# A change to a kernel

A Trainium2 kernel in Tile. Each change is traced through the code before it is run; then its result is given, and at the end why.

## The inputs

From the reference program:

~~~python
D_MODEL = 1024
BATCH = 1
SEQ = 128
DEPTH = 1
DEC_BATCH = 1
DEC_SEQ = 512
PAST_LEN = 128
GRID_W = 64
N_MIXERS = 2
BRANCH_WIDTH = D_MODEL
N_FOURIER_GROUPS = 4
HEAD_DIM = 64
N_HEADS = BRANCH_WIDTH // HEAD_DIM
N_KV_HEADS = 4
GQA_GROUP = N_HEADS // N_KV_HEADS
KV_WIDTH = N_KV_HEADS * HEAD_DIM
WINDOW = 128
BLOCK = 128
ROPE_THETA = 10000.0
EPS = 1e-6
NEG_INF = -1e30
kernel_name = "hybrid_fnet_swa_dit_step"
_drawn_inputs = setup_inputs
def setup_inputs(seed: int = 0) -> dict:
    key = jax.random.key(seed)
    ks = jax.random.split(key, 24)
    f32 = jnp.float32
    D, E = D_MODEL, BRANCH_WIDTH
    nrm = lambda k, shape, s: jax.random.normal(k, shape, f32) * s
    return {
        "x_prompt": nrm(ks[0], (BATCH, SEQ, D), 1.0),
        "x_sample": nrm(ks[1], (DEC_BATCH, DEC_SEQ, D), 1.0),
        "cache_k_l1": nrm(ks[2], (DEC_BATCH, PAST_LEN, N_KV_HEADS, HEAD_DIM), 1.0),
        "cache_v_l1": nrm(ks[3], (DEC_BATCH, PAST_LEN, N_KV_HEADS, HEAD_DIM), 1.0),
        "c": nrm(ks[4], (DEC_BATCH, D), 1.0),
        "c_ctx": nrm(ks[5], (D,), 1.0),
        "norm_w_l0": 1.0 + nrm(ks[6], (D,), 0.02),
        "w_mod_l0": nrm(ks[7], (D, 3 * D), 0.5 * D ** -0.5),
        "b_mod_l0": nrm(ks[8], (3 * D,), 0.02),
        "w_in_l0": nrm(ks[9], (D, 2 * E), D ** -0.5),
        "w_out_l0": nrm(ks[10], (E, D), E ** -0.5),
        "norm_w_l1": 1.0 + nrm(ks[11], (D,), 0.02),
        "w_mod_l1": nrm(ks[12], (D, 3 * D), 0.5 * D ** -0.5),
        "b_mod_l1": nrm(ks[13], (3 * D,), 0.02),
        "w_in_l1": nrm(ks[14], (D, 2 * E + 2 * KV_WIDTH), D ** -0.5),
        "q_norm_w_l1": 1.0 + nrm(ks[15], (HEAD_DIM,), 0.02),
        "k_norm_w_l1": 1.0 + nrm(ks[16], (HEAD_DIM,), 0.02),
        "sink_l1": nrm(ks[17], (N_HEADS,), 0.5),
        "w_out_l1": nrm(ks[18], (E, D), E ** -0.5),
    }
def setup_inputs(seed=0):
    import zlib
    import numpy as np
    out = dict(_drawn_inputs(seed))
    spreads = {}
    factors = {'norm_w_l0': 8.0, 'b_mod_l0': 4.866}
    for name, (base, spread) in spreads.items():
        noise = np.random.default_rng([zlib.crc32(name.encode()), seed]).standard_normal(out[name].shape)
        drawn = base * np.exp(spread * noise) if base else spread * noise
        out[name] = __import__('jax').numpy.asarray(drawn.astype(out[name].dtype))
    for name, factor in factors.items():
        out[name] = (out[name] * factor).astype(out[name].dtype)
    return out
~~~

## The kernel

This version passes the check below. Lines that stand in the diff are not repeated here, as marked.

~~~python
from contextlib import ExitStack
import numpy as np
import concourse.bass as bass
import concourse.tile as tile
from concourse import mybir
from concourse._compat import with_exitstack
F32 = mybir.dt.float32
F32R = mybir.dt.float32r
F16 = mybir.dt.float16
AF = mybir.ActivationFunctionType
ALU = mybir.AluOpType
PSUM = bass.MemoryType.PSUM
P = 128
D = 1024
SL = 512
SC = 128
T = SL + SC
KT = D // P
G = 4
EPS = 1e-6
X_BITS = 8
T_BITS = 23
DESCALE = 2.0 ** -(X_BITS + T_BITS)
BINS = np.concatenate([4 * np.arange(64), 4 * np.arange(64) + 2, 2 * np.arange(128) + 1])
ORDER_L = np.concatenate([BINS, [256], 512 - BINS[1:]])
ORDER_C = np.concatenate([np.arange(64), [64], 128 - np.arange(1, 64)])
ORDER_K = np.concatenate([np.arange(128), [128], 256 - np.arange(1, 128)])
ORDER_E = np.concatenate([256 * g + ORDER_K for g in range(G)])
C_EE, C_EO, C_O0, C_O1, C_CT = 0, 128, 256, 512, 768
# ... lines 30 to 37 stand in the diff
        return np.cos(ang), np.sin(ang)
    s = np.arange(128)
    out = np.zeros((P, C_SEQ))
    c, q = cs(4 * np.arange(64), s, 512)
    q[:, 0] = np.where(s % 2 == 0, 1.0, -1.0)
    out[:, C_EE : C_EE + 128] = np.concatenate([c, q], 1)
    c, q = cs(4 * np.arange(64) + 2, s, 512)
    out[:, C_EO : C_EO + 128] = np.concatenate([c, q], 1)
    for base, at in ((0, C_O0), (128, C_O1)):
        c, q = cs(2 * np.arange(128) + 1, s + base, 512)
        out[:, at : at + 256] = np.concatenate([c, q], 1)
    out *= 2.0**T_BITS / np.sqrt(512 * 256.0)
# ... lines 50 to 56 stand in the diff
    for j in range(2):
        c = 128 * j + np.arange(128)
        ang = 2 * np.pi * ((c[:, None] * k[None, :]) % 256) / 256
        out[:, C_COS + 128 * j : C_COS + 128 * (j + 1)] = np.cos(ang)
        out[:, C_SIN + 128 * j : C_SIN + 128 * (j + 1)] = -np.sin(ang)
    out[:, C_ALT] = np.where(np.arange(128) % 2 == 0, 1.0, -1.0)
    return out.astype(np.float32)
def misc_tables():
# ... lines 65 to 71 stand in the diff
    out[:, C_KV + 1] = 128 / np.sqrt(128 * 256.0)
    return out.astype(np.float32)
# ... lines 74 to 278 stand in the diff
        n = 0
# ... lines 280 to 307 stand in the diff
        nc.vector.tensor_copy(y2[:, 257:512], y1[:, 1:256])
        nc.scalar.copy(y2[0:1, 0:257], pe[0:1, 0:257])
        nc.scalar.copy(y2[0:1, 257:512], pe[0:1, 1:256])
    def channel_context():
# ... lines 312 to 461 stand in the diff
    col = lambda v: f(v).reshape(KT, P).T
    b = f(b_mod)
# ... lines 464 to 472 stand in the diff
                [col(f(c)[0]), col(c_ctx), col(norm_w), col(b[:D]), col(b[D : 2 * D]), col(b[2 * D :])],
                1,
            )
# ... lines 476 to 486 stand in the diff
def kernel(
    x_prompt, x_sample, c, c_ctx, norm_w_l0, w_mod_l0, b_mod_l0, w_in_l0, w_out_l0, **unused
):
    import concourse.bacc as bacc
    from concourse.bass_utils import run_bass_kernel_spmd as run
    arrays = layout(
        x_prompt, x_sample, c, c_ctx, norm_w_l0, w_mod_l0, b_mod_l0, w_in_l0, w_out_l0
    )
    nc = bacc.Bacc("TRN2", target_bir_lowering=False, num_devices=1)
    args, maps = {}, {}
    for name, v in arrays.items():
        maps[f"in_{name}"] = v
        args[name] = nc.dram_tensor(
            f"in_{name}", v.shape, mybir.dt.from_np(v.dtype), kind="ExternalInput"
        ).ap()
    args["out_l"] = nc.dram_tensor("out_l", (D, SL), F32, kind="ExternalOutput").ap()
    args["out_c"] = nc.dram_tensor("out_c", (SC, D), F32, kind="ExternalOutput").ap()
    with tile.TileContext(nc) as tc:
        fourier_step(tc, args)
    r = run(nc, [maps], core_ids=[0]).results[0]
    y_sample = np.empty((1, SL, D), np.float32)
    y_sample[0, ORDER_L] = r["out_l"].T
    y_prompt = np.empty((1, SC, D), np.float32)
    y_prompt[0, ORDER_C] = r["out_c"]
    return y_prompt, y_sample, None, None
~~~

## The check

Each version is built for the chip and then run in the instruction-level simulator with its race detector on. The run must end, and the outputs must be finite and agree with the reference within bounds. A version can fail by a data race, a semaphore race, a deadlock, NaN or inf, wrong values, a read of memory that it has not written, or a refusal by the build. The simulator fills memory that was never written with NaN and refuses most reads of bytes that still belong to an earlier tile. Tile gives a tile its slot at its first write; tiles of one tag take their slots in the order in which the code first writes them, while other ready work may be reordered; a deadlock over slots is found when the kernel is built. The race detector takes semaphore waits and drains, with what follows from them, as order. Queue order serves between TensorE's matmuls and transposes, except in the row-tile case below; on another engine it does not order a compute instruction's write after an earlier compute instruction's read, whatever the distance. It also counts as data races, when nothing orders them, two engines on one PSUM bank and 32-partition quadrant, reads included; two matmuls from different row tiles of one tiling mode into one bank and quadrant; and two Pool instructions in which different Q7 cores both read or both write the same 16 partitions, the cores being counted from each operand's start partition. A wait on an engine's compute instruction covers its earlier compute instructions. Most reads of SBUF or PSUM bytes last written under another tensor's name are refused, padding included.

## Change 1, to the kernel above

~~~diff
--- before.py
+++ after.py
@@ -30,8 +30,8 @@
 C_SEQ = 896
 C_COS, C_SIN, C_ALT = 0, 256, 512
 C_CH = 640
-C_ID, C_SELB, C_SEL, C_KV = 0, 128, 256, 258
-C_MISC = 260
+C_ID, C_SEL, C_KV = 0, 128, 130
+C_MISC = 132
 def seq_tables():
     def cs(bins, rows, n):
         ang = 2 * np.pi * ((rows[:, None] * bins[None, :]) % n) / n
@@ -50,7 +50,7 @@
     c, q = cs(np.arange(64), ORDER_C, 128)
     q[:, 0] = np.where(ORDER_C % 2 == 0, 1.0, -1.0)
     out[:, C_CT : C_CT + 128] = np.concatenate([c, q], 1) * (2.0**T_BITS / np.sqrt(128 * 256.0))
-    return out.astype(np.float32)
+    return out
 def channel_tables():
     out = np.zeros((P, C_CH))
     k = np.arange(128)
@@ -65,7 +65,6 @@
     out = np.zeros((P, C_MISC))
     out[:, C_ID : C_ID + 128] = np.eye(128)
     for j in range(4):
-        out[32 * j + 1, C_SELB : C_SELB + 128] = 1.0
         out[32 * j, C_SEL] = 1.0
         out[32 * j + 1, C_SEL + 1] = 1.0
     out[:, C_KV] = 512 / np.sqrt(512 * 256.0)
@@ -74,205 +73,251 @@
 @with_exitstack
 def fourier_step(ctx: ExitStack, tc: tile.TileContext, a):
     nc = tc.nc
+    ctx.enter_context(tc.manual_schedule())
     const = ctx.enter_context(tc.tile_pool(name="const", bufs=1))
     xpool = ctx.enter_context(tc.tile_pool(name="xpool", bufs=KT))
-    ypool = ctx.enter_context(tc.tile_pool(name="ypool", bufs=1))
-    upool = ctx.enter_context(tc.tile_pool(name="upool", bufs=8))
-    wpool = ctx.enter_context(tc.tile_pool(name="wpool", bufs=4))
-    mpool = ctx.enter_context(tc.tile_pool(name="mpool", bufs=3))
+    wpool = ctx.enter_context(tc.tile_pool(name="wpool", bufs=5))
+    mpool = ctx.enter_context(tc.tile_pool(name="mpool", bufs=4))
     tmp = ctx.enter_context(tc.tile_pool(name="tmp", bufs=2))
-    ps = ctx.enter_context(tc.tile_pool(name="ps", bufs=8, space=PSUM))
-    def bank(name):
-        return ps.tile([P, 512], F32, tag="bank", name=name)
+    acc_ps = ctx.enter_context(tc.tile_pool(name="acc_ps", bufs=1, space=PSUM))
+    side_ps = ctx.enter_context(tc.tile_pool(name="side_ps", bufs=3, space=PSUM))
     p1_cm = tc.tile_pool(name="p1", bufs=1)
     p1 = p1_cm.__enter__()
+    def bank(name):
+        return side_ps.tile([P, 512], F32, tag="side", name=name)
     small = const.tile([P, 6 * KT], F32, name="small")
     misc = const.tile([P, C_MISC], F32, name="misc")
     nc.scalar.dma_start(small, a["small"])
-    seq = p1.tile([P, C_SEQ], F32, name="seq")
-    xn = {}
-    for i in (0, 2, 1, 3):
-        xn[i] = p1.tile([P, D], F32, name=f"xn{i}")
-        nc.sync.dma_start(xn[i], a["x_nat"][i])
-    nc.sync.dma_start(seq, a["seq"])
-    xn[4] = p1.tile([P, D], F32, name="xn4")
-    nc.sync.dma_start(xn[4], a["x_nat"][4])
     nc.scalar.dma_start(misc, a["misc"])
     ident = misc[:, C_ID : C_ID + 128]
     sel = misc[:, C_SEL : C_SEL + 2]
+    H = D // 2
+    xn = [p1.tile([P, D], F32, name=f"xn{i}") for i in range(5)]
+    for i in (0, 2, 1):
+        nc.sync.dma_start(xn[i], a["x_nat"][i])
+    for h in range(2):
+        nc.sync.dma_start(xn[3][:, H * h : H * h + H], a["x_nat"][3][:, H * h : H * h + H])
+    wm = {}
+    def load_mod(k):
+        for q in range(2):
+            wm[k, q] = mpool.tile([P, 4, 256], F32, name=f"wm{k}_{q}", tag="wm")
+            nc.sync.dma_start(wm[k, q], a["w_mod"][k, :, 4 * q : 4 * q + 4, :])
+    load_mod(0)
+    seq_h = const.tile([P, C_SEQ], F16, name="seq_h")
+    seq_l = const.tile([P, C_SEQ], F16, name="seq_l")
+    nc.sync.dma_start(seq_h, a["seq_h"])
+    nc.sync.dma_start(seq_l, a["seq_l"])
+    raw, wsplit = {}, {}
+    def load_piece(n):
+        if n < 48:
+            c, k = divmod(n, KT)
+            src = a["w_in"][c, k] if c < 4 else a["w_out"][c - 4, k]
+            raw[n] = wpool.tile([P, 512], F32, name=f"ws{n}", tag="ws")
+            nc.sync.dma_start(raw[n], src)
+    def split_piece(n):
+        if n < 48:
+            t = raw.pop(n)
+            hi = wpool.tile([P, 512], F32R, name=f"wh{n}", tag="wh")
+            lo = wpool.tile([P, 512], F32R, name=f"wl{n}", tag="wl")
+            nc.scalar.copy(hi, t)
+            nc.vector.tensor_tensor(lo, t, hi, op=ALU.subtract)
+            wsplit[n] = (hi, lo)
+    load_piece(0)
+    load_mod(1)
+    load_piece(1)
+    nc.sync.dma_start(xn[4], a["x_nat"][4])
+    load_piece(2)
+    mhalf = const.tile([P, 1], F32, name="mhalf")
+    warm = const.tile([P, 1], F32, name="warm")
     cs = const.tile([P, KT, 32], F32, name="cs")
+    b_zero = const.tile([P, 2, 257], F32, name="b_zero")
+    bc_zero = const.tile([P, G, 65], F32, name="bc_zero")
+    nc.gpsimd.memset(mhalf, -0.5)
+    nc.scalar.activation(warm, mhalf, AF.Silu)
     nc.gpsimd.memset(cs, 0.0)
+    nc.gpsimd.memset(b_zero, 0.0)
+    nc.gpsimd.memset(bc_zero, 0.0)
     for j in range(2):
         nc.scalar.activation(cs[:, :, j], small[:, j * KT : (j + 1) * KT], AF.Silu)
     nw = small[:, 2 * KT : 3 * KT]
     b_shift = small[:, 3 * KT : 4 * KT]
-    b_gate = small[:, 5 * KT : 6 * KT]
     b_scale = const.tile([P, KT], F32, name="b_scale")
+    nw2 = const.tile([P, KT], F32, name="nw2")
     nc.gpsimd.tensor_scalar(b_scale, small[:, 4 * KT : 5 * KT], 1.0, None, ALU.add)
-    seq_h = const.tile([P, C_SEQ], F16, name="seq_h")
-    seq_l = const.tile([P, C_SEQ], F16, name="seq_l")
-    nc.scalar.copy(seq_h, seq)
-    nc.vector.tensor_tensor(seq_l, seq, seq_h, op=ALU.subtract)
-    ss = const.tile([P, 5], F32, name="ss")
+    nc.gpsimd.tensor_scalar(nw2, nw, DESCALE, None, ALU.mult)
+    ss = const.tile([P, 6], F32, name="ss")
     r256 = const.tile([P, 5], F32, name="r256")
-    mhalf = const.tile([P, 1], F32, name="mhalf")
-    nc.gpsimd.memset(mhalf, -0.5)
-    for i in (0, 2, 1, 3, 4):
+    c1, c0 = 2.0 ** (-2 * X_BITS) / D, EPS * 2.0 ** (-2 * X_BITS)
+    def square(i, cols, at):
         junk = p1.tile([P, D], mybir.dt.bfloat16, name="junk")
-        nc.scalar.activation(junk, xn[i], AF.Square, accum_out=ss[:, i : i + 1])
+        nc.scalar.activation(junk[:, cols], xn[i][:, cols], AF.Square, accum_out=ss[:, at : at + 1])
+    def rms(i, at, plus=None):
         v = tmp.tile([P, 1], F32, name="v")
         nc.gpsimd.tensor_scalar(
-            v, ss[:, i : i + 1], 2.0 ** (-2 * X_BITS) / D, EPS * 2.0 ** (-2 * X_BITS),
-            ALU.mult, ALU.add,
+            v, ss[:, at : at + 1], c1, c0 if plus is None else plus, ALU.mult, ALU.add
         )
-        nc.gpsimd.tensor_tensor(r256[:, i : i + 1], v, mhalf, op=ALU.pow)
-    H = D // 2
-    fold = {}
-    for h in range(2):
-        cols = slice(H * h, H * (h + 1))
-        x = [xn[i][:, cols] for i in range(5)]
-        r = [r256[:, i : i + 1] for i in range(5)]
-        b, s = [], []
-        for i in range(2):
-            y = p1.tile([P, H], F32, name=f"y{i}")
-            nc.scalar.activation(y, x[i + 2], AF.Identity, scale=r[i + 2])
-            bb = p1.tile([P, H], F32, name=f"b{i}")
-            nc.vector.scalar_tensor_tensor(bb, x[i], r[i], y, ALU.mult, ALU.subtract)
-            nc.vector.scalar_tensor_tensor(y, x[i], r[i], y, ALU.mult, ALU.add)
-            b.append(bb)
-            s.append(y)
-        aa = p1.tile([P, H], F32, name="aa")
-        ab = p1.tile([P, H], F32, name="ab")
-        nc.vector.tensor_tensor(aa, s[0], s[1], op=ALU.add)
-        nc.vector.tensor_tensor(ab, s[0], s[1], op=ALU.subtract)
-        for name, t in (("aa", aa), ("ab", ab), ("b0", b[0]), ("b1", b[1])):
-            hi = p1.tile([P, H], F16, name=f"{name}_h{h}")
-            lo = p1.tile([P, H], F16, name=f"{name}_l{h}")
-            nc.scalar.copy(hi, t)
-            nc.vector.tensor_tensor(lo, t, hi, op=ALU.subtract)
-            fold[name, h] = (hi, lo)
-        hi = p1.tile([P, H], F16, name=f"c_h{h}")
-        lo = p1.tile([P, H], F16, name=f"c_l{h}")
-        nc.scalar.activation(hi, x[4], AF.Identity, scale=r[4])
-        nc.vector.scalar_tensor_tensor(lo, x[4], r[4], hi, ALU.mult, ALU.subtract)
-        fold["c", h] = (hi, lo)
-    def modulate(blk, out):
-        pm = bank(f"pm{blk}")
-        wm = []
-        for q in range(2):
-            t = mpool.tile([P, 4, 256], F32, name="wm", tag="wm")
-            nc.sync.dma_start(t, a["w_mod"][blk, :, 4 * q : 4 * q + 4, :])
-            wm.append(t)
-        for ko in range(KT):
-            j = ko % 4
-            nc.tensor.matmul(
-                pm[32 * j : 32 * j + 32, 0:256], cs[:, ko, :], wm[ko // 4][:, j, :],
-                start=ko < 4, stop=ko >= 4,
-            )
-        part = tmp.tile([P, 256], F32, name="part")
-        nc.vector.tensor_copy(part, pm[:, 0:256])
-        for j in range(2):
-            nc.tensor.matmul(
-                pm[:, 256 + 2 * j : 258 + 2 * j], part[:, 128 * j : 128 * j + 128], sel,
-                start=True, stop=True,
-            )
-        out(pm[:, 256:260], part)
-    am = const.tile([P, KT, 2], F32, name="am")
+        if i is not None:
+            nc.gpsimd.tensor_tensor(r256[:, i : i + 1], v, mhalf, op=ALU.pow)
+        return v
+    fold = {
+        n: [p1.tile([P, D], F16, name=f"{n}_{q}") for q in "hl"] for n in ("aa", "ab", "b0", "b1", "c")
+    }
+    part = {n: p1.tile([P, H], F32, name=n) for n in ("y0", "y1", "b0", "b1", "s0", "s1", "aa", "ab")}
+    def at_half(c0, c1):
+        return slice(c0 % H, c0 % H + c1 - c0)
+    def fold_pair(i, c0, c1, early=False):
+        to, of = at_half(c0, c1), slice(c0, c1)
+        y, b, s = (part[n][:, to] for n in (f"y{i}", f"b{i}", f"s{i}"))
+        r = r256[:, i : i + 1]
+        r2 = r256[:, i + 2 : i + 3]
+        if early:
+            nc.vector.tensor_scalar(y, xn[i + 2][:, of], r2, None, ALU.mult)
+        else:
+            nc.scalar.activation(y, xn[i + 2][:, of], AF.Identity, scale=r2)
+        nc.vector.scalar_tensor_tensor(s, xn[i][:, of], r, y, ALU.mult, ALU.add)
+        nc.vector.scalar_tensor_tensor(b, xn[i][:, of], r, y, ALU.mult, ALU.subtract)
+    def fold_split(n, c0, c1):
+        to, of = at_half(c0, c1), slice(c0, c1)
+        hi, lo = fold[n]
+        nc.scalar.copy(hi[:, of], part[n][:, to])
+        nc.vector.tensor_tensor(lo[:, of], part[n][:, to], hi[:, of], op=ALU.subtract)
+    def fold_ctx(c0, c1):
+        hi, lo = (x[:, c0:c1] for x in fold["c"])
+        r = r256[:, 4:5]
+        nc.scalar.activation(hi, xn[4][:, c0:c1], AF.Identity, scale=r)
+        nc.vector.scalar_tensor_tensor(lo, xn[4][:, c0:c1], r, hi, ALU.mult, ALU.subtract)
+    def fold_rest(c0, c1):
+        to = at_half(c0, c1)
+        s0, s1, aa, ab = (part[n][:, to] for n in ("s0", "s1", "aa", "ab"))
+        nc.vector.tensor_tensor(aa, s0, s1, op=ALU.add)
+        nc.vector.tensor_tensor(ab, s0, s1, op=ALU.subtract)
+        for n in ("b0", "b1", "aa", "ab"):
+            fold_split(n, c0, c1)
     sh = const.tile([P, KT, 2], F32, name="sh")
     a2 = const.tile([P, KT, 2], F32, name="a2")
     a8 = const.tile([P, KT, 2], F32, name="a8")
     sh2 = const.tile([P, KT, 2], F32, name="sh2")
+    mods = {}
+    def modulate(k):
+        pm = bank(f"pm{k}")
+        for ko in range(KT):
+            j = ko % 4
+            nc.tensor.matmul(
+                pm[32 * j : 32 * j + 32, 0:256], cs[:, ko, :], wm[k, ko // 4][:, j, :],
+                start=ko < 4, stop=ko >= 4,
+            )
+        t = tmp.tile([P, 256], F32, name="part")
+        nc.scalar.copy(t, pm[:, 0:256])
+        mods[k] = (pm, t)
     def scale_shift(k):
-        def out(m, part):
-            nc.vector.tensor_scalar(
-                am[:, k, :], m[:, 0:2], b_scale[:, k : k + 1], nw[:, k : k + 1],
-                ALU.add, ALU.mult,
-            )
-            nc.vector.tensor_scalar(
-                sh[:, k, :], m[:, 2:4], b_shift[:, k : k + 1], None, ALU.add
-            )
-            nc.gpsimd.tensor_scalar(a2[:, k, :], am[:, k, :], DESCALE, None, ALU.mult)
-            nc.gpsimd.tensor_scalar(a8[:, k, :], am[:, k, :], 2.0**-X_BITS, None, ALU.mult)
-            nc.gpsimd.tensor_tensor(
-                sh2[:, k, :], sh[:, k, :], misc[:, C_KV : C_KV + 2], op=ALU.mult
-            )
-        return out
-    gate = const.tile([P, KT, 2], F32, name="gate")
-    def piece(src, name):
-        t = wpool.tile([P, 512], F32, name=f"{name}_s", tag="ws", bufs=3)
-        nc.sync.dma_start(t, src)
-        hi = wpool.tile([P, 512], F32R, name=f"{name}_h", tag="wh")
-        lo = wpool.tile([P, 512], F32R, name=f"{name}_l", tag="wl")
-        nc.scalar.copy(hi, t)
-        nc.vector.tensor_tensor(lo, t, hi, op=ALU.subtract)
-        return hi, lo
-    def products(acc, accc, w, act, k):
-        (wh, wl), (xh, xl) = w, act
-        three = ((wh, xh), (wh, xl), (wl, xh))
-        for f in range(4):
-            for n, (w_, x_) in enumerate(three):
-                nc.tensor.matmul(
-                    acc[f], w_[:, 128 * f : 128 * f + 128], x_[:, 0:SL],
-                    start=k == 0 and n == 0, stop=k == KT - 1 and n == 2,
-                )
-        for n, (w_, x_) in enumerate(three):
+        pm, t = mods.pop(k)
+        m = pm[:, 256:260]
+        for j in range(2):
             nc.tensor.matmul(
-                accc, x_[:, SL:T], w_, start=k == 0 and n == 0, stop=k == KT - 1 and n == 2
-            )
-    xs = [None] * KT
-    ctx_ps = [None, None]
-    def sequence(k):
-        h, kk = k // 4, slice(128 * (k % 4), 128 * (k % 4) + 128)
-        pl = bank(f"pl{k}")
-        view = pl.rearrange("p (q n) -> p q n", q=2)
-        jobs = [
-            ("aa", C_EE, view[:, :, 0:64], 128, True, True),
-            ("ab", C_EO, view[:, :, 64:128], 128, True, True),
-            ("b0", C_O0, view[:, :, 128:256], 256, True, False),
-            ("b1", C_O1, view[:, :, 128:256], 256, False, True),
-        ]
-        if k % 4 == 0:
-            ctx_ps[h] = bank(f"pc{h}")
-        pc = ctx_ps[h][:, kk]
-        jobs.append(("c", C_CT, pc, 128, True, True))
+                m[:, 2 * j : 2 * j + 2], t[:, 128 * j : 128 * j + 128], sel, start=True, stop=True
+            )
+        nc.vector.tensor_scalar(
+            a2[:, k, :], m[:, 0:2], b_scale[:, k : k + 1], nw2[:, k : k + 1], ALU.add, ALU.mult
+        )
+        nc.vector.tensor_scalar(sh[:, k, :], m[:, 2:4], b_shift[:, k : k + 1], None, ALU.add)
+        nc.vector.scalar_tensor_tensor(
+            sh2[:, k, :], m[:, 2:4], b_shift[:, k : k + 1], misc[:, C_KV : C_KV + 2], ALU.add, ALU.mult
+        )
+    xs, seqs = {}, {}
+    ctx_ps = {}
+    def seq_products(k, jobs):
+        kk = slice(P * k, P * k + P)
         for name, at, out, width, first, last in jobs:
-            hi, lo = fold[name, h]
+            hi, lo = fold[name]
             tb = slice(at, at + width)
             for n, (x_, t_) in enumerate(((hi, seq_h), (hi, seq_l), (lo, seq_h))):
                 nc.tensor.matmul(
-                    out, x_[:, kk], t_[:, tb],
-                    start=first and n == 0, stop=last and n == 2,
+                    out, x_[:, kk], t_[:, tb], start=first and n == 0, stop=last and n == 2
                 )
+    def sequence(k):
+        pl = bank(f"pl{k}")
+        view = pl.rearrange("p (q n) -> p q n", q=2)
+        seq_products(
+            k,
+            [
+                ("b0", C_O0, view[:, :, 128:256], 256, True, False),
+                ("b1", C_O1, view[:, :, 128:256], 256, False, True),
+                ("aa", C_EE, view[:, :, 0:64], 128, True, True),
+                ("ab", C_EO, view[:, :, 64:128], 128, True, True),
+            ],
+        )
+        seqs[k] = pl
+    def evacuate(k):
         xh = xpool.tile([P, T], F32R, name=f"xh{k}", tag="ah")
         xl = xpool.tile([P, T], F32R, name=f"xl{k}", tag="al")
-        for j, (src, cols) in enumerate(((pl, slice(0, SL)), (pc, slice(SL, T)))):
-            s = a2[:, k, j : j + 1]
-            x0 = tmp.tile([P, 1], F32, name="x0")
-            nc.vector.tensor_scalar(x0, src[:, 0:1], s, sh2[:, k, j : j + 1], ALU.mult, ALU.add)
-            nc.scalar.activation(xh[:, cols], src, AF.Identity, scale=s)
-            nc.vector.scalar_tensor_tensor(xl[:, cols], src, s, xh[:, cols], ALU.mult, ALU.subtract)
-            c0 = cols.start
-            nc.gpsimd.tensor_copy(xh[:, c0 : c0 + 1], x0)
-            nc.gpsimd.tensor_tensor(xl[:, c0 : c0 + 1], x0, xh[:, c0 : c0 + 1], op=ALU.subtract)
         xs[k] = (xh, xl)
-    cht = {}
-    def channel_consts():
-        ch = p1.tile([P, C_CH], F32, name="ch")
-        nc.scalar.dma_start(ch, a["ch"])
-        hi = const.tile([P, C_CH], F32R, name="ch_h")
-        lo = const.tile([P, C_SIN + 256], F32R, name="ch_l")
-        nc.scalar.copy(hi, ch)
-        nc.vector.tensor_tensor(lo, ch[:, 0:512], hi[:, 0:512], op=ALU.subtract)
-        cht["h"], cht["l"] = hi, lo
-    y_l = [ypool.tile([P, SL], F32, name=f"yl{e}") for e in range(KT)]
-    y_c = ypool.tile([P, KT, SC], F32, name="yc")
-    uc_h = ypool.tile([P, KT, SC], F32R, name="uc_h")
-    uc_l = ypool.tile([P, KT, SC], F32R, name="uc_l")
+        modulated(k, 0, seqs.pop(k), 0)
+    def sequence_ctx(k):
+        pc = bank(f"pc{k}")
+        seq_products(k, [("c", C_CT, pc[:, 0:128], 128, True, True)])
+        modulated(k, 1, pc[:, 0:128], SL)
+    def modulated(k, j, src, c0):
+        xh, xl = xs[k]
+        c1 = c0 + src.shape[-1]
+        s = a2[:, k, j : j + 1]
+        x0 = tmp.tile([P, 1], F32, name="x0")
+        nc.vector.tensor_scalar(x0, src[:, 0:1], s, sh2[:, k, j : j + 1], ALU.mult, ALU.add)
+        rest = slice(c0 + 1, c1)
+        nc.scalar.activation(xh[:, rest], src[:, 1:], AF.Identity, scale=s)
+        nc.vector.scalar_tensor_tensor(
+            xl[:, rest], src[:, 1:], s, xh[:, rest], ALU.mult, ALU.subtract
+        )
+        nc.gpsimd.tensor_copy(xh[:, c0 : c0 + 1], x0)
+        nc.gpsimd.tensor_tensor(xl[:, c0 : c0 + 1], x0, xh[:, c0 : c0 + 1], op=ALU.subtract)
+    accs = {}
+    def chunk(c):
+        if c not in accs:
+            accs[c] = [acc_ps.tile([P, 512], F32, name=f"acc{c}_{f}", tag=f"acc{f}") for f in range(5)]
+            if c == 5:
+                accs[c].append(bank("acc5_5"))
+        return accs[c]
+    def three(n, act):
+        (wh, wl), (xh, xl) = wsplit[n], act
+        return ((wh, xh), (wl, xh), (wh, xl))
+    def product(n, f, act, cols=slice(0, SL)):
+        c, k = divmod(n, KT)
+        acc = chunk(c)[f][:, cols] if cols.start == 0 else chunk(c)[5][:, cols]
+        for i, (w_, x_) in enumerate(three(n, act)):
+            nc.tensor.matmul(
+                acc, w_[:, P * f : P * f + P], x_[:, cols],
+                start=k == 0 and i == 0, stop=k == KT - 1 and i == 2,
+            )
+    def product_ctx(n, act):
+        c, k = divmod(n, KT)
+        acc = chunk(c)[4]
+        for i, (w_, x_) in enumerate(three(n, act)):
+            nc.tensor.matmul(
+                acc, x_[:, SL:T], w_, start=k == 0 and i == 0, stop=k == KT - 1 and i == 2
+            )
+    ch_h = const.tile([P, C_CH], F32R, name="ch_h")
+    ch_l = const.tile([P, C_SIN + 256], F32R, name="ch_l")
+    chs = {}
+    def load_channel_tables():
+        chs["raw"] = p1.tile([P, C_CH], F32, name="ch")
+        nc.sync.dma_start(chs["raw"], a["ch"])
+    def split_channel_tables():
+        t = chs.pop("raw")
+        nc.scalar.copy(ch_h, t)
+        nc.vector.tensor_tensor(ch_l, t[:, 0:512], ch_h[:, 0:512], op=ALU.subtract)
+    late = {}
+    def open_late():
+        p1_cm.__exit__(None, None, None)
+        p2 = ctx.enter_context(tc.tile_pool(name="p2", bufs=KT))
+        late["xt"] = late["u"] = p2
+        late["yl"] = [p2.tile([P, SL], F32, name=f"yl{e}", tag="y") for e in range(KT)]
+        late["yc"] = p2.tile([P, KT, SC], F32, name="yc", bufs=1)
+        late["uch"] = p2.tile([P, KT, SC], F32R, name="uc_h", bufs=1)
+        late["ucl"] = p2.tile([P, KT, SC], F32R, name="uc_l", bufs=1)
     def three_by_two(out, at, uh, ul):
         n = 0
         for j in range(2):
             tb = slice(at + 128 * j, at + 128 * j + 128)
-            for t_, u_ in ((cht["h"], uh), (cht["h"], ul), (cht["l"], uh)):
+            for t_, u_ in ((ch_h, uh), (ch_h, ul), (ch_l, uh)):
                 nc.tensor.matmul(out, t_[:, tb], u_[j], start=n == 0, stop=n == 5)
                 n += 1
     def alternate(out, uh, ul):
@@ -280,28 +325,28 @@
         for j in range(2):
             for u_ in (uh, ul):
                 nc.tensor.matmul(
-                    out, cht["h"][:, C_ALT : C_ALT + 128], u_[j], start=n == 0, stop=n == 3
+                    out, ch_h[:, C_ALT : C_ALT + 128], u_[j], start=n == 0, stop=n == 3
                 )
                 n += 1
-    def split_bank(src, name):
-        hi = upool.tile([P, SL], F32R, name=f"{name}_h", tag="u")
-        lo = upool.tile([P, SL], F32R, name=f"{name}_l", tag="u")
-        nc.scalar.copy(hi, src)
-        nc.vector.tensor_tensor(lo, src, hi, op=ALU.subtract)
-        return hi, lo
-    b_zero = const.tile([P, 2, 257], F32, name="b_zero")
-    bc_zero = const.tile([P, G, 65], F32, name="bc_zero")
-    nc.gpsimd.memset(b_zero, 0.0)
-    nc.gpsimd.memset(bc_zero, 0.0)
-    def channel_latent(g, u):
+    us = {}
+    def split_u(c):
+        for f in range(4):
+            src = accs[c][f]
+            hi = late["u"].tile([P, SL], F32R, name=f"uh{c}_{f}", tag="u")
+            lo = late["u"].tile([P, SL], F32R, name=f"ul{c}_{f}", tag="u")
+            nc.scalar.copy(hi, src)
+            nc.vector.tensor_tensor(lo, src, hi, op=ALU.subtract)
+            us[4 * c + f] = (hi, lo)
+    def channel_latent(g):
         pa, pb, pe = bank(f"pa{g}"), bank(f"pb{g}"), bank(f"pe{g}")
+        u = [us.pop(2 * g), us.pop(2 * g + 1)]
         uh, ul = [x[0] for x in u], [x[1] for x in u]
         three_by_two(pb[:, 0:256], C_SIN, [x[:, 256:512] for x in uh], [x[:, 256:512] for x in ul])
         three_by_two(pa[:, 0:258], C_COS, [x[:, 0:258] for x in uh], [x[:, 0:258] for x in ul])
         alternate(pe[:, 0:258], [x[:, 0:258] for x in uh], [x[:, 0:258] for x in ul])
         bs = b_zero[:, g % 2, :]
         nc.scalar.copy(bs[:, 1:256], pb[:, 1:256])
-        y1, y2 = y_l[2 * g], y_l[2 * g + 1]
+        y1, y2 = late["yl"][2 * g], late["yl"][2 * g + 1]
         nc.vector.tensor_tensor(y1[:, 0:257], pa[:, 0:257], bs, op=ALU.add)
         nc.vector.tensor_tensor(y2[:, 0:257], pa[:, 0:257], bs, op=ALU.subtract)
         nc.vector.tensor_copy(y1[:, 257:512], y2[:, 1:256])
@@ -312,150 +357,264 @@
         pa, pb, pe = bank("pac"), bank("pbc"), bank("pec")
         va, ve = (x[:, 0 : 66 * G].rearrange("p (g n) -> p g n", g=G) for x in (pa, pe))
         vb = pb[:, 0 : 64 * G].rearrange("p (g n) -> p g n", g=G)
-        uh, ul = ([x[:, j::2, :] for j in range(2)] for x in (uc_h, uc_l))
+        uh, ul = ([x[:, j::2, :] for j in range(2)] for x in (late["uch"], late["ucl"]))
         three_by_two(vb, C_SIN, [x[:, :, 64:128] for x in uh], [x[:, :, 64:128] for x in ul])
         three_by_two(va, C_COS, [x[:, :, 0:66] for x in uh], [x[:, :, 0:66] for x in ul])
         alternate(ve, [x[:, :, 0:66] for x in uh], [x[:, :, 0:66] for x in ul])
         nc.scalar.copy(bc_zero[:, :, 1:64], vb[:, :, 1:64])
-        y1, y2 = y_c[:, 0::2, :], y_c[:, 1::2, :]
+        y1, y2 = late["yc"][:, 0::2, :], late["yc"][:, 1::2, :]
         nc.vector.tensor_tensor(y1[:, :, 0:65], va[:, :, 0:65], bc_zero, op=ALU.add)
         nc.vector.tensor_tensor(y2[:, :, 0:65], va[:, :, 0:65], bc_zero, op=ALU.subtract)
         nc.vector.tensor_copy(y1[:, :, 65:128], y2[:, :, 1:64])
         nc.vector.tensor_copy(y2[:, :, 65:128], y1[:, :, 1:64])
         nc.scalar.copy(y2[0:1, :, 0:65], ve[0:1, :, 0:65])
         nc.scalar.copy(y2[0:1, :, 65:128], ve[0:1, :, 1:64])
-    def turn(src, name):
-        t = tmp.tile([P, 512], F32, name=f"{name}_t", tag="t", bufs=4)
-        nc.scalar.copy(t, src)
-        pt = bank(f"{name}_p")
+    turned = {}
+    def turn_copy(c):
+        turned[c] = tmp.tile([P, 512], F32, name=f"turn{c}", tag="turn")
+        nc.scalar.copy(turned[c], accs[c][4])
+    def turn(c):
+        pt, t = bank(f"turned{c}"), turned.pop(c)
         for e in range(4):
             nc.tensor.transpose(pt[:, 128 * e : 128 * e + 128], t[:, 128 * e : 128 * e + 128], ident)
         return pt
+    def turn_u(c):
+        view = turn(c).rearrange("p (e n) -> p e n", e=4)
+        hi, lo = (x[:, 4 * c : 4 * c + 4, :] for x in (late["uch"], late["ucl"]))
+        nc.scalar.copy(hi, view)
+        nc.vector.tensor_tensor(lo, view, hi, op=ALU.subtract)
+    rb = const.tile([P, T], F32, name="rb")
+    xt, hs = {}, {}
+    def spread_rms(i):
+        pr = bank(f"pr{i}")
+        for j in range(4 * i, min(4 * i + 4, 5)):
+            nc.tensor.matmul(
+                pr[:, P * (j % 4) : P * (j % 4) + P],
+                r256[:, j : j + 1].to_broadcast([P, P]), ident, start=True, stop=True,
+            )
+        if i == 0:
+            rt = tmp.tile([P, T], F32, name="rt", tag="t", bufs=4)
+            nc.scalar.copy(rt[:, 0:SL], pr)
+            for at, src in (
+                (0, rt[:, 0:256:4]), (64, rt[:, 2:256:4]), (128, rt[:, 1:256:2]),
+                (256, rt[:, 256:257]), (257, rt[:, 508:256:-4]), (320, rt[:, 510:256:-4]),
+                (384, rt[:, 511:256:-2]),
+            ):
+                nc.gpsimd.tensor_copy(rb[:, at : at + src.shape[-1]], src)
+        else:
+            nc.scalar.copy(rb[:, SL:T], pr[:, 0:P])
+    def load_tokens(k):
+        xt[k] = late["xt"].tile([P, T], F32, name=f"xt{k}", tag="xt")
+        nc.sync.dma_start(xt[k], a["x_t"][k])
+    def plain(k):
+        hh = xpool.tile([P, T], F32R, name=f"hh{k}", tag="ah")
+        hl = xpool.tile([P, T], F32R, name=f"hl{k}", tag="al")
+        t1 = tmp.tile([P, T], F32, name="t1", tag="t", bufs=4)
+        for j, cols in enumerate((slice(0, SL), slice(SL, T))):
+            s, b = a8[:, k, j : j + 1], sh[:, k, j : j + 1]
+            nc.vector.scalar_tensor_tensor(
+                t1[:, cols], xt[k][:, cols], s, rb[:, cols], ALU.mult, ALU.mult
+            )
+            nc.scalar.activation(hh[:, cols], t1[:, cols], AF.Identity, bias=b)
+            nc.vector.scalar_tensor_tensor(
+                hl[:, cols], t1[:, cols], b, hh[:, cols], ALU.add, ALU.subtract
+            )
+        hs[k] = (hh, hl)
+    ys, zs = {}, {}
+    def silu_z(c):
+        for f in range(4):
+            zs[f] = tmp.tile([P, SL], F32, name=f"z{f}", tag="t", bufs=4)
+            nc.scalar.activation(zs[f], accs[c][f], AF.Silu)
+    def mix(c, f):
+        y = late["yl"][4 * (c - 2) + f]
+        nc.vector.tensor_tensor(y, y, zs[f], op=ALU.mult)
+    def mix_ctx(c):
+        pt = turn(c)
+        zc = tmp.tile([P, 4, SC], F32, name="zc", tag="turn")
+        nc.scalar.activation(zc.rearrange("p e n -> p (e n)"), pt, AF.Silu)
+        y = late["yc"][:, 4 * (c - 2) : 4 * (c - 2) + 4, :]
+        nc.vector.tensor_tensor(y, y, zc, op=ALU.mult)
+    def split_y(e):
+        yh = xpool.tile([P, T], F32R, name=f"yh{e}", tag="ah")
+        yl = xpool.tile([P, T], F32R, name=f"yl{e}", tag="al")
+        for src, cols in ((late["yl"][e], slice(0, SL)), (late["yc"][:, e, :], slice(SL, T))):
+            nc.scalar.copy(yh[:, cols], src)
+            nc.vector.tensor_tensor(yl[:, cols], src, yh[:, cols], op=ALU.subtract)
+        ys[e] = (yh, yl)
+    gate = const.tile([P, KT], F32, name="gate")
+    ones = const.tile([P, P], F32, name="ones")
+    nc.gpsimd.memset(ones, 1.0)
+    gacc, xc, wg = {}, {}, {}
+    def load_gate(ko):
+        wg[ko] = mpool.tile([P, D], F32, name=f"wg{ko}", tag="wm")
+        nc.sync.dma_start(wg[ko], a["w_gate"][ko])
+    def gate_products(ko):
+        w = wg.pop(ko)
+        if ko == 0:
+            for n in range(2):
+                for j in range(2):
+                    gacc[j, n] = late["u"].tile([P, 512], F32, name=f"gacc{j}{n}", tag="u")
+                    nc.gpsimd.memset(gacc[j, n], 0.0)
+                    nc.sync.dma_start(gacc[j, n][0:1, :], a["b_gate"][:, 512 * n : 512 * n + 512])
+                xc[n] = late["u"].tile([P, 512], F32, name=f"xc{n}", tag="u")
+                nc.sync.dma_start(xc[n], a["x_nat"][4][:, 512 * n : 512 * n + 512])
+        for n in range(2):
+            for j in range(2):
+                t = gacc[j, n]
+                nc.vector.scalar_tensor_tensor(
+                    t, w[:, 512 * n : 512 * n + 512], cs[:, ko, j : j + 1], t, ALU.mult, ALU.add
+                )
+    gb = {}
+    def gates():
+        pg = bank("pg")
+        for d in range(KT):
+            nc.tensor.matmul(
+                pg[:, d : d + 1], gacc[0, d // 4][:, P * (d % 4) : P * (d % 4) + P], ones[:, 0:1],
+                start=True, stop=True,
+            )
+        nc.vector.tensor_copy(gate, pg[:, 0:KT])
+        for n in range(2):
+            pb = bank(f"pgb{n}")
+            nc.tensor.matmul(pb, ones, gacc[1, n], start=True, stop=True)
+            gb[n] = late["u"].tile([P, 512], F32, name=f"gb{n}", tag="u")
+            nc.scalar.copy(gb[n], pb)
+    def finish(c, f, cols=slice(0, SL)):
+        d = 4 * (c - 4) + f
+        w = cols.stop - cols.start
+        o = tmp.tile([P, SL], F32, name="o", tag="t", bufs=4)
+        nc.vector.scalar_tensor_tensor(
+            o[:, 0:w], accs[c][f if cols.start == 0 else 5][:, cols], gate[:, d : d + 1], xt[d][:, cols], ALU.mult, ALU.add
+        )
+        nc.sync.dma_start(a["out_l"][P * d : P * d + P, cols], o[:, 0:w])
+    def finish_ctx(c):
+        o = tmp.tile([P, 512], F32, name="oc", tag="t", bufs=4)
+        nc.vector.tensor_tensor(o, accs[c][4], gb[c - 4], op=ALU.mult)
+        nc.vector.tensor_tensor(o, o, xc[c - 4], op=ALU.add)
+        nc.sync.dma_start(a["out_c"][:, 512 * (c - 4) : 512 * (c - 4) + 512], o)
+    square(0, slice(0, D), 0)
+    rms(0, 0)
+    square(2, slice(0, D), 2)
+    rms(2, 2)
+    square(1, slice(0, D), 1)
+    rms(1, 1)
+    square(3, slice(0, H), 3)
+    v3 = rms(None, 3)
+    square(3, slice(H, D), 5)
+    rms(3, 5, v3)
+    fold_pair(0, 0, H, True)
+    fold_pair(1, 0, P, True)
+    fold_rest(0, P)
+    spread_rms(0)
+    modulate(0)
+    load_mod(2)
+    split_piece(0)
+    sequence(0)
+    scale_shift(0)
+    evacuate(0)
+    fold_pair(1, P, H)
+    fold_rest(P, 2 * P)
+    hooks = {}
+    def at(n, i, fn, *args):
+        hooks.setdefault((n, i), []).append((fn, args))
+    def fold_tile(k):
+        c0, c1 = P * k, P * k + P
+        if c0 >= H:
+            fold_pair(0, c0, c1)
+            fold_pair(1, c0, c1)
+        fold_rest(c0, c1)
+    for n in range(48):
+        at(n, 0, load_piece, n + 3 if n < 8 else n + 4)
+        if n == 8:
+            at(n, 0, load_piece, 11)
+        if n == 0:
+            at(n, 2, split_piece, 1)
+        elif n < 7:
+            at(n, 0, split_piece, n + 1)
+        elif n == 7:
+            at(n, 0, split_piece, 8)
+            at(n, 1, split_piece, 9)
+        else:
+            at(n, 1, split_piece, n + 2)
+    at(1, 4, sequence_ctx, 0)
+    at(1, 4, sequence_ctx, 1)
+    for k in range(KT):
+        n = k - 1
+        if n >= 0:
+            at(n, 2, modulate, k)
+            if k + 2 < KT:
+                at(n, 2, load_mod, k + 2)
+            at(n, 2, sequence, k)
+            at(n, 2, scale_shift, k)
+            at(n, 2, evacuate, k)
+        if n >= 1:
+            at(n, 4, sequence_ctx, k)
+        if k >= 2:
+            at(k - 2, 2, fold_tile, k)
+        at(max(k, 1), 4, lambda k: product_ctx(k, xs[k]), k)
+    at(0, 3, square, 4, slice(0, D), 4)
+    at(0, 3, rms, 4, 4)
+    at(0, 3, fold_ctx, 0, H)
+    at(1, 3, fold_ctx, H, D)
+    at(2, 5, spread_rms, 1)
+    def plain_scale():
+        nc.gpsimd.tensor_scalar(a8, a2, 2.0**-X_BITS / DESCALE, None, ALU.mult)
+    at(3, 0, load_channel_tables)
+    at(5, 5, split_channel_tables)
+    at(6, 5, open_late)
+    at(7, 5, plain_scale)
+    for k in range(KT):
+        at(7 + k, 5, load_tokens, k)
+        at(9 + k, 2, plain, k)
     for c in range(2):
-        acc = [bank(f"u{c}_{f}") for f in range(4)]
-        accc = bank(f"uc{c}")
-        for k in range(KT):
-            if c == 0:
-                modulate(k, scale_shift(k))
-                sequence(k)
-            w = piece(a["w_in"][c, k], f"wu{c}_{k}")
-            products(acc, accc, w, xs[k], k)
-        if c == 0:
-            channel_consts()
-        u = [split_bank(acc[f], f"u{c}{f}") for f in range(4)]
-        for g in range(2):
-            channel_latent(2 * c + g, u[2 * g : 2 * g + 2])
-        pt = turn(accc, f"uc{c}")
-        view = pt.rearrange("p (e n) -> p e n", e=4)
-        nc.scalar.copy(uc_h[:, 4 * c : 4 * c + 4, :], view)
-        nc.vector.tensor_tensor(
-            uc_l[:, 4 * c : 4 * c + 4, :], view, uc_h[:, 4 * c : 4 * c + 4, :], op=ALU.subtract
-        )
-        if c == 0:
-            p1_cm.__exit__(None, None, None)
-            p2_cm = tc.tile_pool(name="p2", bufs=KT)
-            p2 = ctx.enter_context(p2_cm)
-            rb = const.tile([P, T], F32, name="rb")
-            pr = [bank("pr0"), bank("pr1")]
-            for i in range(5):
-                nc.tensor.matmul(
-                    pr[i // 4][:, 128 * (i % 4) : 128 * (i % 4) + 128],
-                    r256[:, i : i + 1].to_broadcast([P, P]), ident, start=True, stop=True,
-                )
-            p = pr[0]
-            nc.scalar.copy(rb[:, 0:64], p[:, 0:256:4])
-            nc.scalar.copy(rb[:, 64:128], p[:, 2:256:4])
-            nc.scalar.copy(rb[:, 128:256], p[:, 1:256:2])
-            nc.scalar.copy(rb[:, 256:257], p[:, 256:257])
-            nc.scalar.copy(rb[:, 257:320], p[:, 508:256:-4])
-            nc.scalar.copy(rb[:, 320:384], p[:, 510:256:-4])
-            nc.scalar.copy(rb[:, 384:512], p[:, 511:256:-2])
-            nc.scalar.copy(rb[:, SL:T], pr[1][:, 0:128])
-            hs, xt = [], []
-            for k in range(KT):
-                x_ = p2.tile([P, T], F32, name=f"xt{k}", tag="xt")
-                nc.sync.dma_start(x_, a["x_t"][k])
-                hh = p2.tile([P, T], F32R, name=f"hh{k}", tag="hh")
-                hl = p2.tile([P, T], F32R, name=f"hl{k}", tag="hl")
-                t1 = tmp.tile([P, T], F32, name="t1", tag="t", bufs=4)
-                for j, cols in enumerate((slice(0, SL), slice(SL, T))):
-                    s, b = a8[:, k, j : j + 1], sh[:, k, j : j + 1]
-                    nc.vector.scalar_tensor_tensor(
-                        t1[:, cols], x_[:, cols], s, rb[:, cols], ALU.mult, ALU.mult
-                    )
-                    nc.scalar.activation(hh[:, cols], t1[:, cols], AF.Identity, bias=b)
-                    nc.vector.scalar_tensor_tensor(
-                        hl[:, cols], t1[:, cols], b, hh[:, cols], ALU.add, ALU.subtract
-                    )
-                hs.append((hh, hl))
-                xt.append(x_)
-    channel_context()
-    ys = [None] * KT
-    for c in range(2):
-        acc = [bank(f"z{c}_{f}") for f in range(4)]
-        accc = bank(f"zc{c}")
-        for k in range(KT):
-            w = piece(a["w_in"][2 + c, k], f"wz{c}_{k}")
-            products(acc, accc, w, hs[k], k)
-        pt = turn(accc, f"zc{c}")
-        zc = tmp.tile([P, 4, SC], F32, name="zc", tag="t", bufs=4)
-        nc.scalar.activation(zc.rearrange("p e n -> p (e n)"), pt, AF.Silu)
-        nc.vector.tensor_tensor(
-            y_c[:, 4 * c : 4 * c + 4, :], y_c[:, 4 * c : 4 * c + 4, :], zc, op=ALU.mult
-        )
+        n = 8 * c + 8
+        at(n, 0, split_u, c)
+        at(n, 0, turn_copy, c)
+        at(n, 3, turn_u, c)
+        at(n + 1, 2, channel_latent, 2 * c)
+        at(n + 2, 2, channel_latent, 2 * c + 1)
+    at(19, 2, channel_context)
+    for ko in range(KT):
+        at(17 + ko, 5, load_gate, ko)
+        at(19 + ko, 3, gate_products, ko)
+    at(30, 2, gates)
+    for c in (2, 3):
+        n = 8 * c + 8
+        at(n, 0, silu_z, c)
+        at(n, 0, turn_copy, c)
         for f in range(4):
-            e = 4 * c + f
-            z = tmp.tile([P, SL], F32, name="z", tag="t", bufs=4)
-            nc.scalar.activation(z, acc[f], AF.Silu)
-            nc.vector.tensor_tensor(y_l[e], y_l[e], z, op=ALU.mult)
-            yh = xpool.tile([P, T], F32R, name=f"yh{e}", tag="ah")
-            yl = xpool.tile([P, T], F32R, name=f"yl{e}", tag="al")
-            nc.scalar.copy(yh[:, 0:SL], y_l[e])
-            nc.vector.tensor_tensor(yl[:, 0:SL], y_l[e], yh[:, 0:SL], op=ALU.subtract)
-            nc.scalar.copy(yh[:, SL:T], y_c[:, e, :])
-            nc.vector.tensor_tensor(yl[:, SL:T], y_c[:, e, :], yh[:, SL:T], op=ALU.subtract)
-            ys[e] = (yh, yl)
-        if c == 0:
-            gb = [upool.tile([P, 512], F32, name=f"gb{n}", tag="u") for n in range(2)]
-            bg = [upool.tile([P, 512], F32, name=f"bg{n}", tag="u") for n in range(2)]
-            xc = [upool.tile([P, 512], F32, name=f"xc{n}", tag="u") for n in range(2)]
-            for n in range(2):
-                cols = slice(512 * n, 512 * n + 512)
-                nc.sync.dma_start(bg[n], a["b_gate"][:, cols].to_broadcast([P, 512]))
-                nc.sync.dma_start(xc[n], a["x_nat"][4][:, cols])
-            for blk in range(4):
-                def out(m, part, blk=blk):
-                    for j in range(2):
-                        nc.vector.tensor_scalar(
-                            gate[:, 2 * blk + j, :], m[:, 2 * j : 2 * j + 2],
-                            b_gate[:, 2 * blk + j : 2 * blk + j + 1], None, ALU.add,
-                        )
-                    pg = bank(f"pg{blk}")
-                    nc.tensor.matmul(
-                        pg[:, 0:256], misc[:, C_SELB : C_SELB + 128], part, start=True, stop=True
-                    )
-                    cols = slice(256 * (blk % 2), 256 * (blk % 2) + 256)
-                    nc.vector.tensor_tensor(
-                        gb[blk // 2][:, cols], pg[:, 0:256], bg[blk // 2][:, cols], op=ALU.add
-                    )
-                modulate(KT + blk, out)
-    for c in range(2):
-        acc = [bank(f"o{c}_{f}") for f in range(4)]
-        accc = bank(f"oc{c}")
-        for e in range(KT):
-            w = piece(a["w_out"][c, e], f"wo{c}_{e}")
-            products(acc, accc, w, ys[e], e)
-        for f in range(4):
-            d = 4 * c + f
-            o = tmp.tile([P, SL], F32, name="o", tag="t", bufs=4)
-            nc.vector.scalar_tensor_tensor(
-                o, acc[f], gate[:, d, 0:1], xt[d][:, 0:SL], ALU.mult, ALU.add
-            )
-            nc.sync.dma_start(a["out_l"][128 * d : 128 * d + 128, :], o)
-        o = tmp.tile([P, 512], F32, name="oc", tag="t", bufs=4)
-        nc.vector.tensor_tensor(o, accc, gb[c], op=ALU.mult)
-        nc.vector.tensor_tensor(o, o, xc[c], op=ALU.add)
-        nc.sync.dma_start(a["out_c"][:, 512 * c : 512 * c + 512], o)
+            at(n, 1, mix, c, f)
+            at(n + 1 + f, 0, split_y, 4 * (c - 2) + f)
+        at(n, 3, mix_ctx, c)
+    for f in range(4):
+        at(40, 0, finish, 4, f)
+    at(40, 0, finish_ctx, 4)
+    def run(n, i):
+        for fn, args in hooks.get((n, i), ()):
+            fn(*args)
+    whole, halves = (slice(0, SL),), (slice(0, SL // 2), slice(SL // 2, SL))
+    acts = {0: xs, 1: xs, 2: hs, 3: hs, 4: ys, 5: ys}
+    for n in range(44):
+        c, k = divmod(n, KT)
+        for i in range(5):
+            run(n, i)
+            if i < 4:
+                for cols in halves if c == 5 and i == 3 else whole:
+                    product(n, i, acts[c][k], cols)
+        if c:
+            product_ctx(n, acts[c][k])
+        run(n, 5)
+    last = range(44, 48)
+    for n in last:
+        if n in raw:
+            split_piece(n)
+    for n in last:
+        product_ctx(n, ys[n % KT])
+    finish_ctx(5)
+    for f in range(4):
+        for cols in whole if f < 3 else halves:
+            for n in last:
+                product(n, f, ys[n % KT], cols)
+            finish(5, f, cols)
 def layout(x_prompt, x_sample, c, c_ctx, norm_w, w_mod, b_mod, w_in, w_out):
     f = lambda v: np.asarray(v)
     xs, xp = f(x_sample)[0], f(x_prompt)[0][ORDER_C]
@@ -464,9 +623,10 @@
     wm = f(w_mod).reshape(KT, P, 3, D)
     ss = np.stack([wm[:, :, 1], wm[:, :, 0]], 2).reshape(KT, P, 2, KT, P)
     ss = ss.transpose(3, 1, 0, 2, 4).reshape(KT, P, KT, 2 * P)
-    gt = wm[:, :, 2].reshape(KT, P, 4, 256).transpose(2, 1, 0, 3)
     order_in = np.concatenate([np.arange(D), D + ORDER_E])
     cat = np.ascontiguousarray
+    seq = seq_tables()
+    seq_h = seq.astype(np.float16)
     return {
         "small": cat(
             np.concatenate(
@@ -476,11 +636,13 @@
         ),
         "x_nat": cat(np.concatenate([xs, xp]).reshape(5, P, D)),
         "x_t": cat(np.concatenate([xs[ORDER_L], xp]).T.reshape(KT, P, T)),
-        "w_mod": cat(np.concatenate([ss, gt])),
+        "w_mod": cat(ss),
+        "w_gate": cat(wm[:, :, 2]),
         "b_gate": cat(b[2 * D :].reshape(1, D)),
         "w_in": cat(f(w_in)[:, order_in].reshape(KT, P, 4, 512).transpose(2, 0, 1, 3)),
         "w_out": cat(f(w_out)[ORDER_E].reshape(KT, P, 2, 512).transpose(2, 0, 1, 3)),
-        "seq": seq_tables(),
+        "seq_h": seq_h,
+        "seq_l": (seq - seq_h).astype(np.float16),
         "ch": channel_tables(),
         "misc": misc_tables(),
     }
~~~

### Trace

1. The diff, hunk by hunk.
 - Constants: C_SELB goes; misc is 132 wide, with ident 0:128, sel 128:130, KV 130:132.
 - `seq_tables` returns float64; `misc_tables` loses the SELB rows.
 - Body: `tc.manual_schedule()`; PSUM becomes `acc_ps` (five tags, bufs 1) plus `side` (bufs 3); SBUF tags ws/wh/wl have 5, wm 4, ah/al 8, and xt/y/u in p2 have 8. The modulation, fold, sequence and gate code is rewritten, and a hook table orders most of it.
 - Channel code: renamed tiles, `split_u`, `late`.
 - Tail: turn, plain, mix, gates, finish, and the loop over 48 weight pieces.
 - Layout: `w_gate`, `seq_h`, `seq_l`; `w_mod` keeps eight blocks.

2. PSUM space. Five acc banks plus three side banks make 8, exactly the eight 2 KiB banks per partition that the Trainium skill's PSUM page gives.

3. Could the acc tags deadlock? `chunk(c)` is called inside the first product of the chunk. For c=1 that is n=8; hook (8,0) has already issued `split_u(0)` and `turn_copy(0)`, the last readers of acc0_0..acc0_4. For c=0 the context products run at `at(max(k, 1), 4, ...)`, the last at (7,4). For c=2, (16,0) drains c=1; for c=3 and c=4, `silu_z` and `turn_copy` run at (24,0) and (32,0); for c=5, `finish` and `finish_ctx` run at (40,0). Every release precedes its successor's first write in code order.

4. Side banks, three slots. Preamble: pr0, pm0, pl0; pr0 ends at its copy, pm0 at `scale_shift(0)`, pl0 at `evacuate(0)`. A middle trip, (2,2): pm3, pl3, both drained in that hook; then (2,4) takes pc3. `channel_latent(0)` at (9,2) takes three banks after turned0 was drained at (8,3). `gates` takes three at (30,2). acc5_5 stays from n=40, after the last other side tile (turned3 at (32,3)). No cycle.

5. Weight pieces. Pieces 0, 1 and 2 are preloaded; n=0 loads 3, n=7 loads 10, n=8 loads 12 and then 11, n=43 loads 47. Splits: 0 in the preamble, 1 at (0,2), n+1 up to 8 at (7,0), 9 at (7,1), then n+2. Is piece 11 loaded before its split at (9,1)? Yes, at (8,0). At the tail raw holds 46 and 47; wh then holds 44..47, four of 5 slots. Raw never holds more than about four.

6. wm. Blocks 0 and 1 fill four slots; `load_mod(2)` follows `modulate(0)`, and in (n,2) `load_mod(k+2)` follows `modulate(k)`. Gate tiles, [P,1024], are the same bytes; they load at 17+ko and are consumed at 19+ko, so in code order two at most live.

7. ah/al, eight slots. hh0 is written at (9,2); xs[0] was last read by piece 8. hh7 at (16,2) follows piece 15. yh0 at (25,0) follows piece 24, which is hs[0]'s last. yh7 at (36,0) comes before its use at 39. These close.

8. u slots. `split_u(0)` fills eight; the two latents free four each at (9,2) and (10,2). `split_u(1)` at 16 is freed by 18. Then gacc (4), xc (2) and gb (2) make exactly eight, all held to their uses. That is tight but closed.

9. Unwritten reads? `sequence(1)` at (0,2) needs fold columns 128:256: the preamble's `fold_rest(P, 2 * P)` wrote them. `sequence(k)` at k-1 follows `fold_tile(k)` at k-2. For k=4, part columns 0:128 are reused after the preamble's splits consumed them. `sequence_ctx(0)` at (1,4) follows `fold_ctx(0, H)` at (0,3); `sequence_ctx(4)` at (3,4) follows `fold_ctx(H, D)` at (1,3). xh columns: 0 from Pool, 1..511 from ACT, 512 from Pool, 513..639 from ACT; all are written. `product_ctx(0)` at (1,4) is registered after both early `sequence_ctx` entries.

10. Do the has_written bits survive the reordered jobs? b0 starts, b1 accumulates and stops, and only then do aa and ab use start in the same bank. The skill's PSUM page says start clears bits and not data, so the finished b columns stand. In `scale_shift`, the start into pm columns 256:260 comes after columns 0:256 are finished and copied; its operand `t` depends on that copy, so PE and ACT are ordered.

11. Values. a2 = (m+b_scale)·nw·DESCALE, as before; a8 = a2·2^-8/DESCALE restores am·2^-8, and `plain_scale` at (7,5) follows `scale_shift(7)` at (6,2) and precedes `plain(0)`. `rms(3, 5, v3)` adds two half sums, with EPS once; v3 and the new v occupy the two v slots. seq_h peaks near 46341, inside fp16. rb: 64+64+128+1+63+64+128 = 512 columns, plus 128 from r256[:,4].

12. Gate. gacc accumulates w_gate[ko]·cs[:,ko,j]; row 0 carries the bias once, its DMA after the memset on the same tile. Matmul with `ones` sums partitions; gate[:,d] reads columns 128·(d%4) of gacc[0,d//4], and gb broadcasts the context row. The last product is at (26,3), before (30,2). The scheme agrees with the former block-sum.

13. p1 to p2. `open_late` at (6,5) follows `sequence_ctx(7)` at (6,4) and `split_channel_tables` at (5,5). p2 is about 64 KiB, xpool 40, wpool 30, mpool 16, tmp about 17, const about 15: near 182 KiB, far below 208.

14. Engine legality. Pool touches only SBUF (rt, a8, x0, gacc, among others), with every operand starting at partition 0. `scale_shift`, `finish` and `finish_ctx` have one PSUM tensor input each. fp32r matmul widths stay 128, 256, 258, 264 or 512. The split final tile uses acc[3] 0:256 and acc5_5 256:512, each with its own start at k=0 and stop at k=7.

15. Weighing. The riskiest new access is the exact fit of the eight u slots beside single-buffered acc banks; the lines `at(n, 0, split_u, c)` ahead of `chunk(c)`'s first product, and `gates` last, close it. No traced line leads to a failure, so a pass is expected; some risk remains in builder rules not visible here.

Verdict before the run: it passes the check (chance of passing: 83 in 100).

### Result

The version passed the check.

## Why change 1 passed

A near version deadlocked:

~~~text
DeadlockException: Deadlock detected!
Tile turn2_1600 (needed by I-1601, InstTensorCopy from kernel.py::374) is waiting for a slot of tag 't' of pool 'tmp' (bufs=4); all of that tag's slots are held by z0_1592, z1_1594, z2_1596, z3_1598.
Tile ws31_1706 (needed by I-1707, InstDMACopy from kernel.py::116) is waiting for a slot of tag 'ws' of pool 'wpool' (bufs=5); all of that tag's slots are held by ws26_1536, ws27_1563, ws28_1590, ws29_1644, ws30_1675.
If the tiles on a line above must be live at the same time, raise bufs= for their tag or give some of them another tag.
  line 663, in kernel: with tile.TileContext(nc) as tc:
~~~

From that version to this one (the hunks that bear on the fault; 12 others are left out):

~~~diff
--- before.py
+++ after.py
@@ -371,5 +372,5 @@
     turned = {}
     def turn_copy(c):
-        turned[c] = tmp.tile([P, 512], F32, name=f"turn{c}", tag="t", bufs=4)
+        turned[c] = tmp.tile([P, 512], F32, name=f"turn{c}", tag="turn")
         nc.scalar.copy(turned[c], accs[c][4])
     def turn(c):
@@ -430,5 +431,5 @@
     def mix_ctx(c):
         pt = turn(c)
-        zc = tmp.tile([P, 4, SC], F32, name="zc", tag="zc", bufs=1)
+        zc = tmp.tile([P, 4, SC], F32, name="zc", tag="turn")
         nc.scalar.activation(zc.rearrange("p e n -> p (e n)"), pt, AF.Silu)
         y = late["yc"][:, 4 * (c - 2) : 4 * (c - 2) + 4, :]
~~~

The tightest place is n=24 (and n=32). `silu_z` writes z0..z3, which fill all four slots of tag "t"; `turn_copy` follows in the same hook, before any `mix` has read a z. The line that keeps it right is `turned[c] = tmp.tile([P, 512], F32, name=f"turn{c}", tag="turn")`. Its tag has the pool's two slots: turn2 takes one and `zc`, in `mix_ctx`, the other.

The near version put turn2 in tag "t" with `bufs=4`. Its message says that turn2_1600 waits for a slot held by z0_1592, z1_1594, z2_1596 and z3_1598. A z is freed by `mix` at (24,1). `split_piece(26)` was registered ahead of `mix` at that point. Its `nc.scalar.copy(hi, t)` stands behind the turn2 copy on ScalarE, and its subtract stands ahead of `mix` on VectorE. So turn2 waits for `mix`, which waits for the subtract, which waits for the hi copy, which waits behind turn2. This chain is likely: the message names the slots, not the queue links. The second line fits it. ws26 cannot be freed without that split, and ws27 to ws30 fill the other four slots, so ws31 waits.

The rule, slots taken at first write in code order per tag, is the stated check's, and the message fits it.

On a chip. No chip run of this version is shown, and a pass in the simulator leaves that open.

The trace in hindsight. The forecast was right, but the decisive risk was not examined. Steps 3 to 8 count the acc, side, ws/wh, wm, ah/al and u slots. No step counts tag "t" or "turn" at n=24, where four z tiles fill "t"; only step 13 sizes them, inside tmp. Step 15's "The riskiest new access is the exact fit of the eight u slots" is not where the near version broke: that was tag "t". Step 13's "const about 15" is low: the printed const tiles sum to 16508 bytes, about 16.1 KiB before padding. Its "tmp about 17" is high: the tags part, turn, t, v and x0 sum to 16400 bytes, about 16.0 KiB before padding. The two nearly cancel, so the conclusion stands. Step 15's "ahead of `chunk(c)`'s first product" names the wrong chunk: `split_u(c)` reads the banks that chunk c has filled and stands ahead of the first product of chunk c+1, as step 3 has it. The other recounts hold: p2 is 65536 bytes, rb's pieces fill 512 columns, and the seq peak is 46341. The pass settles step 15's doubt about the builder.

To carry over. When a hand-ordered Tile schedule fills every slot of a tag, check whether the next tile of that tag is written before the readers that free them. Follow each engine's order, since an unrelated copy and subtract between them can close the cycle.
